# A change to a kernel

A Trainium2 kernel in Tile. Each change is traced through the code before it is run; then its result is given, and at the end why.

## The inputs

From the reference program:

~~~python
D_MODEL = 1024
BATCH = 1
SEQ = 512
DEPTH = 2
GRID_W = 64
CTX_LEN = 256
N_MIXERS = 2
EPS = 1e-6
NA_HEADS = 16
NA_HEAD_DIM = D_MODEL // NA_HEADS
WIN_H = 8
WIN_W = 16
HG_HEADS = 8
HG_EXPAND = 128
HG_FDIM = HG_HEADS * HG_EXPAND
HG_HEAD_V = D_MODEL // HG_HEADS
CHUNK = 64
D_FF = -(-(8 * D_MODEL) // (3 * 256)) * 256
N_NA_LAYERS = (DEPTH + 1) // 2
N_HG_LAYERS = DEPTH // 2
ATT_PATTERNS = ((128, 1), (512, 4), (2048, 16))
N_ATT_GROUPS = 3
ATT_HEADS_PER_GROUP = 4
ATT_HEAD_DIM = 128
ATT_QKV = N_ATT_GROUPS * ATT_HEADS_PER_GROUP * ATT_HEAD_DIM
ATT_OUT = ATT_HEADS_PER_GROUP * ATT_HEAD_DIM
ATT_BLOCK = 128
RET_HEADS = 4
RET_QK_DIM = D_MODEL // RET_HEADS
RET_V_DIM = D_MODEL // RET_HEADS
RET_QK = RET_HEADS * RET_QK_DIM
RET_WIDTH = RET_HEADS * RET_V_DIM
RET_CHUNK = 128
ROPE_BASE = 10000.0
NEG_INF = -1e30
SPLIT_SIZES = (ATT_QKV, ATT_QKV, ATT_QKV, ATT_OUT, RET_QK, RET_QK, RET_WIDTH, RET_WIDTH, D_MODEL, D_MODEL)
IN_WIDTH = sum(SPLIT_SIZES)
def setup_inputs(seed=0):
    out = dict(first_inputs(seed))
    for name, value in second_inputs(seed + 1).items():
        if name != "x":
            out[name + "_2"] = value
    return out
def setup_inputs(seed=0):
    import zlib
    import numpy as np
    out = dict(_drawn_inputs(seed))
    spreads = {}
    factors = {'norm1_g': 5.918,
     'norm2_g': 2.892,
     'na_q_gain': 8.0,
     'na_k_gain': 8.0,
     'na_rpb': 6.495,
     'hg_lower': 4.837,
     'hg_norm_g': 7.287,
     'norm_w_2': 8.0,
     'b_ada_2': 8.0,
     'ret_gn_w_2': 27.793,
     'final_norm_w_2': 33.733}
    for name, (base, spread) in spreads.items():
        noise = np.random.default_rng([zlib.crc32(name.encode()), seed]).standard_normal(out[name].shape)
        drawn = base * np.exp(spread * noise) if base else spread * noise
        out[name] = jnp.asarray(drawn.astype(out[name].dtype))
    for name, factor in factors.items():
        out[name] = (out[name] * factor).astype(out[name].dtype)
    return out
~~~

## The kernel

This version passes the check below. Parts that the changes do not touch are left out, as marked.

~~~python
import math
from contextlib import ExitStack, nullcontext
import numpy as np
import concourse.bass as bass
import concourse.tile as tile
from concourse import mybir
F32 = mybir.dt.float32
F32R = mybir.dt.float32r
BF = mybir.dt.bfloat16
I32 = mybir.dt.int32
U8 = mybir.dt.uint8
AF = mybir.ActivationFunctionType
OP = mybir.AluOpType
AX = mybir.AxisListType
D = 1024
KT = 8
EPS = 1e-6
NEG = -1e30
LAT, CTX = 512, 256
FF = 2816
GW, ROWS = 64, 8
KBASE = (0, 8, 24, 32)
BOFF = (16, 8, 8, 0)
BVAR = (0, 1, 1, 2)
# ... lines 25 to 34 left out
for _ in range(4):
# ... lines 36 to 40 left out
class Acts:
# ... lines 42 to 45 left out
    def row(self, k):
        return [x[:, k, :] for x in self.lat]
    def crow(self, k):
        return [x[k // 4][:, k % 4, :] for x in self.ctx]
    def tok(self, k, t):
        if t < 4:
            return [x[:, k, t * 128:(t + 1) * 128] for x in self.lat]
        return [x[k // 4][:, k % 4, (t - 4) * 128:(t - 3) * 128] for x in self.ctx]
class Prog:
    def __init__(self, ctx, tc, I, out, upto=None, dump=None):
        self.ctx, self.tc, self.nc, self.I, self.out = ctx, tc, tc.nc, I, out
        self.upto, self.dump = upto, dump or {}
        P = lambda name, **k: ctx.enter_context(tc.tile_pool(name=name, **k))
        self.sb = P("sb", bufs=1)
        self.dr = P("dr", bufs=1, space=bass.MemoryType.DRAM)
# ... lines 61 to 63 left out
        self.rows = {}
        self.pending = []
        self.nstat = 0
        self.nacc = 3
    held = ()
    def psum(self):
        return self.tc.tile_pool(name="ps", bufs=1, reuse_waits="tile", space=bass.MemoryType.PSUM)
    def x4(self, name="x"):
        return self.sb.tile([128, 1024], F32, name=name, tag="x4", bufs=6)
    def t2(self, name="t", n=512, dt=F32):
        return self.sb.tile([128, n], dt, name=name, tag="t2", bufs=6)
    def tt(self, tag, bufs, n=512, dt=F32):
        return self.tp.tile([128, n], dt, name=tag, tag=tag, bufs=bufs)
    def acc(self, n=512):
        return self.ps.tile([128, n], F32, name="pacc", tag="acc", bufs=self.nacc)
    def weights(self, srcs, kt, own=None):
        nc = self.nc
        n = sum(s.shape[2] for s in srcs)
        parts = []
        step, big = 512 // n, 1024 // n
        for k in range(0, kt, step):
            if k % big == 0:
                raw = self.sb.tile([128, big, n], F32, name="wraw", tag="wraw", bufs=3)
# ... lines 87 to 96 left out
                hi = self.sb.tile([128, step, n], F32R, name="whi", tag="whi", bufs=6)
# ... lines 98 to 105 left out
    def wcols(self, w, c0, n, k0=0, kt=KT):
        return w[k0 * 128:(k0 + kt) * 128, c0:c0 + n].rearrange("(k p) n -> p k n", p=128)
    def mm3(self, out, lh, rh, first, last):
        nc = self.nc
        nc.tensor.matmul(out, lh[0], rh[0], start=first, stop=False)
        nc.tensor.matmul(out, lh[0], rh[1], start=False, stop=False)
        self.lastmm = nc.tensor.matmul(out, lh[1], rh[0], start=False, stop=last)
    def rsqrt(self, ss, scale, n, name="rs"):
        V = self.nc.vector
        t, r, u = (self.sb.tile([128, n], F32, name=name + x, tag="rs" + x, bufs=4) for x in "mru")
        V.tensor_scalar(t, ss, scale, EPS, op0=OP.mult, op1=OP.add)
        V.tensor_scalar(u.bitcast(I32), t.bitcast(I32), 1, None, op0=OP.logical_shift_right)
        V.tensor_scalar(r.bitcast(I32), u.bitcast(I32), -1.0, float(0x5f3759df), op0=OP.mult, op1=OP.add)
        for _ in range(3):
# ... lines 120 to 141 left out
    def setup(self):
        nc, sb, I = self.nc, self.sb, self.I
        self.cols = sb.tile([128, NCOL], F32, name="cols")
        nc.sync.dma_start(self.cols, I["cols"])
        self.idf = sb.tile([128, 128], F32, name="idf")
# ... lines 147 to 152 left out
        nc.vector.tensor_scalar(self.ones, self.idf, 0.0, 1.0, op0=OP.mult, op1=OP.add)
# ... lines 154 to 164 left out
    def ada_first(self):
        nc, sb, ps = self.nc, self.sb, self.ps
        cc = self.cc = sb.tile([128, 8, 2], F32, name="cc")
        nc.vector.tensor_copy(cc[:, :, 0], self.cact[:, 0, :])
        nc.vector.tensor_copy(cc[:, :, 1], self.cact[:, 1, :])
        sel = sb.tile([128, 2, 2], F32, name="sel")
        nc.gpsimd.memset(sel, 0.0)
        for v in range(2):
            nc.gpsimd.memset(sel[:, v, v:v + 1], 1.0)
        w = self.I["ada_w"][0]
        rows = self.tp.tile([2, 8, 256], F32, name="adarows")
        later = []
        for c in range(8):
            halves = []
            for h in range(2):
                raw = self.tp.tile([128, 4, 256], F32, name="araw", tag="araw", bufs=12)
                nc.sync.dma_start(raw, self.wcols(w, c * 256, 256, 4 * h, 4))
                halves.append(raw)
            raw = lambda k: halves[k // 4][:, k % 4, :]
            out = lambda c, pm: nc.scalar.activation(rows[:, c, :], pm, AF.Copy)
            if c in (1, 3, 5):
                accs = []
                for v in range(2):
                    acc = self.tp.tile([128, 256], F32, name="gacc", tag="gacc", bufs=4)
                    nc.vector.tensor_scalar(acc, raw(0), cc[:, 0, v:v + 1], None, op0=OP.mult)
                    for k in range(1, KT):
                        nc.vector.scalar_tensor_tensor(acc, raw(k), cc[:, k, v:v + 1], acc, op0=OP.mult, op1=OP.add)
                    accs.append(acc)
                later.append((c, accs))
                continue
            pm = ps.tile([2, 256], F32, name="pm", tag="s", bufs=2)
            for k in range(KT):
                nc.tensor.matmul(pm, cc[:, k, :], raw(k), start=(k == 0), stop=(k == KT - 1))
            out(c, pm)
            if c in (4, 6, 7):
                c, accs = later.pop(0)
                pm = ps.tile([2, 256], F32, name="pm", tag="s", bufs=2)
                for v in range(2):
                    nc.tensor.matmul(pm, sel[:, v, :], accs[v], start=(v == 0), stop=(v == 1))
                out(c, pm)
        pc = ps.tile([128, 16, 2], F32, name="pc", tag="s", bufs=2)
        for j in range(16):
            nc.tensor.transpose(pc[:, j, :], rows[:, j // 2, (j % 2) * 128:(j % 2 + 1) * 128], self.idf[0:2, 0:2])
        b = self.col("ada_b0")
        m = sb.tile([128, 2, 16], F32, name="m1")
        A = sb.tile([128, 2, 8], F32, name="A1")
        for v in range(2):
            nc.vector.tensor_add(m[:, v, :], pc[:, :, v], b[:, 0:16])
            nc.vector.scalar_tensor_tensor(A[:, v, :], m[:, v, 8:16], 1.0, self.col("n1_0"), op0=OP.add, op1=OP.mult)
        return A, m[:, :, 0:8]
    def mark(self, label):
        self.marks.append((int(self.nc.get_next_instruction_name().split("-")[1]), label))
def l0_mixer(S):
    with S.psum() as S.ps:
        with S.tc.tile_pool(name="l0s", bufs=1, reuse_waits="tile") as S.tp:
# ... lines 220 to 226 stand in the diff
        with S.tc.tile_pool(name="wo", side="right", bufs=1, reuse_waits="tile") as S.tp:
            l0_out(S)
def ffn(S, l, xs, xout, more):
    nc, sb, I = S.nc, S.sb, S.I
    nt = len(xs)
    n = 128 * nt
    hT = Acts(S, nt == 6)
    for v in range(nt // 3):
        room = iter(("araw", "araw", "gate", "gate"))
        norm_block(S, xs[4 * v:4 * v + 4], *mod_cols(S, "sh2", "sc2", f"n2_{l}", l, v), (hT.row, hT.crow)[v],
                   lambda: halves(S.tp.tile([128, D], F32, name="xn", tag=next(room), bufs=2)),
                   (("au", 4), ("out", 2)) if v == 0 else (("out", 2),))
    wi, wo = I["ffn_w_in"][l], I["ffn_w_out"][l]
    fp, ps = S.tp, S.ps
    gts = []
    jobs = [j for wn, ll, p, vv in more for j in gemv_jobs(S, fp, wn, ll, p, vv, ps, ("gv", 1))]
    every = (len(jobs) + 18) // 19
    late = (1000, 300)[l]
    def dense(f):
        S.mark("ffn_in")
        W = S.weights([S.wcols(wi, f * 128, 128), S.wcols(wi, FF + f * 128, 128)], KT)
        out = [ps.tile([128, 512], F32, name="pau", tag="au", bufs=4) for _ in range(2)]
        for h, k in [(h, k) for k in range(KT) for h in range(2)] if f == 0 else \
                [(h, k) for h in range(2) for k in range(KT)]:
            w = [q[:, h * 128:(h + 1) * 128] for q in W(k)]
            S.mm3(out[h], w, hT.row(k), k == 0, k == KT - 1)
        if nt == 6:
            out.append(ps.tile([128, 512], F32, name="pc", tag="c", bufs=1))
            for h in range(2):
                for k in range(KT):
                    w = [q[:, h * 128:(h + 1) * 128] for q in W(k)]
                    S.mm3(out[2][:, h * 256:(h + 1) * 256], w, hT.crow(k), k == 0, k == KT - 1)
# ... lines 259 to 262 left out
    for gi, gn in enumerate(groups):
        gts = []
        for f in range(f0, f0 + gn):
# ... lines 266 to 270 left out
            if l == 0:
                gv = g[:, 0:512].rearrange("p (r c) -> p c r", r=ROWS)
                nc.vector.tensor_mul(gv, *[x.rearrange("p (c r) -> p c r", r=ROWS) for x in (sa[:, 0:512], pu)])
            else:
                nc.vector.tensor_mul(g[:, 0:512], sa[:, 0:512], pu)
            if nt == 6:
                nc.scalar.activation(sa[:, 512:768], pc[0][:, 0:256], AF.Silu)
                nc.vector.tensor_mul(g[:, 512:768], sa[:, 512:768], pc[0][:, 256:512])
            gh = fp.tile([128, n], F32R, name="gh", tag="gh", bufs=7)
            gl = fp.tile([128, n], F32R, name="gl", tag="gl", bufs=7)
            nc.scalar.activation(gh, g, AF.Copy)
# ... lines 282 to 289 stand in the diff
            gates = [gate_bcast(S, "g2", l, v) for v in range(2 if nt == 6 else 1)]
        last = gi == len(groups) - 1
        Ws = []
        def out_tile(i, h):
            S.mark("ffn_out")
            p = ps.tile([128, 512], F32, name="po", tag="out", bufs=2)
            sl = slice(i * 128, (i + 1) * 128)
            for k in range(gn):
                S.mm3(p, [q[:, sl] for q in gts[k]], Ws[h](k), k == 0, k == gn - 1)
            residual_add(S, ys[i], p, gates[i // 4], h * 512, 512)
        cols = lambda h: S.weights([S.wcols(wo, h * 512, 512, f0, gn)], gn)
# ... lines 301 to 305 left out
        else:
            for h in range(2):
                Ws.append(cols(h))
                for i in range(nt):
                    out_tile(i, h)
        f0 += gn
    return ys
def l0_ffn(S):
    nc = S.nc
    scr = S.dr.tile([LAT, D], F32, name="grid_x")
    for t in range(4):
        nc.sync.dma_start(grid_rows(scr, t), S.xs[t])
    def xout(t):
        if t >= 4:
            return S.xs[t]
# ... lines 321 to 327 stand in the diff
def l1_ffn(S):
    more = [("w_ada_2", l, p, (2,)) for l in range(2) for p in PARTS["w_ada_2"]]
    with S.psum() as S.ps, S.tc.tile_pool(name="ffn", side="right", bufs=1, reuse_waits="tile") as S.tp:
        S.xs = ffn(S, 1, S.xs, lambda t: S.xs[t], more)
PARTS = {"ada_w": ("sh1", "sc1", "g1", "sh2", "sc2", "g2"), "w_ada_2": ("sh", "sc", "g")}
def gemv_jobs(S, pool, wname, layer, part, vecs, ps, tag):
    nc = S.nc
    i = PARTS[wname].index(part)
    w = S.I[wname][layer]
    bias = S.I[{"ada_w": "ada_b", "w_ada_2": "b_ada_2"}[wname]]
    for v in vecs:
        S.rows[part, layer, v] = S.dr.tile([1, D], F32, name=f"row_{part}_{layer}_{v}")
    def step(c):
        S.mark(f"gemv {part}{layer}")
        p0 = S.tc.cur_priority
        S.tc.cur_priority = p0 + S.late
        c0 = i * D + c * 256
        halves = []
        for h in range(2):
            raw = pool.tile([128, 4, 256], F32, name="araw", tag="araw", bufs=2)
            nc.sync.dma_start(raw, S.wcols(w, c0, 256, 4 * h, 4))
            halves.append(raw)
        for v in vecs:
            acc = pool.tile([128, 256], F32, name="gacc", tag="gacc", bufs=1)
            for k in range(KT):
                r, cv = halves[k // 4][:, k % 4, :], S.cact[:, v, k:k + 1]
                if k == 0:
                    nc.vector.tensor_scalar(acc, r, cv, None, op0=OP.mult)
                else:
                    nc.vector.scalar_tensor_tensor(acc, r, cv, acc, op0=OP.mult, op1=OP.add)
            a2 = pool.tile([128, 2, 256], F32R, name="gacc2", tag="gacc2", bufs=4)
            nc.scalar.activation(a2[:, 0, :], acc, AF.Copy)
            nc.vector.tensor_sub(a2[:, 1, :], acc, fr(a2[:, 0, :]))
            S.pending.append((a2, bias[layer:layer + 1, c0:c0 + 256], S.rows[part, layer, v][:, c * 256:(c + 1) * 256],
# ... lines 362 to 396 stand in the diff
    p0 = S.tc.cur_priority
    with S.tc.issue_after(after):
        while S.pending:
            two = [S.pending.pop(0) for _ in S.pending[:2]]
            n = 256 * len(two)
            S.mark("gemv sum")
            S.tc.cur_priority = two[0][3]
            b, r = [pool.tile([1, 512], F32, name=x, tag=x, bufs=1) for x in ("modb", "modrow")]
            pg = ps.tile([128, 512], F32, name="pg", tag=tag[0], bufs=tag[1])
            for i, (a2, bias, _, _) in enumerate(two):
                sl = slice(i * 256, i * 256 + 256)
                nc.sync.dma_start(b[:, sl], bias)
                for j in range(2):
                    nc.tensor.matmul(pg[:, sl], S.ones, a2[:, j, :], start=(j == 0), stop=(j == 1))
            nc.vector.tensor_add(r[:, 0:n], b[:, 0:n], pg[0:1, 0:n])
            for i, x in enumerate(two):
                nc.sync.dma_start(x[2], r[:, i * 256:i * 256 + 256])
    S.tc.cur_priority = p0
def gate_bcast(S, part, layer, v, pool=None, tag="gate", bufs=2):
    g = (pool or S.tp).tile([128, D], F32, name="gate", tag=tag, bufs=bufs)
    r = S.rows[part, layer, v]
    S.nc.sync.dma_start(g, bass.AP(tensor=r.tensor, offset=r.offset, ap=[[0, 128], [1, D]]))
    return g
def mod_cols(S, sh, sc, g, layer, v):
    nc, sb = S.nc, S.sb
    m = sb.tile([128, 2, KT], F32, name="modc", tag="modc", bufs=4)
    for j, part in enumerate((sc, sh)):
        r = S.rows[part, layer, v]
        nc.sync.dma_start(m[:, j, :], bass.AP(tensor=r.tensor, offset=r.offset, ap=[[1, 128], [128, KT]]))
    A = sb.tile([128, KT], F32, name="modA", tag="modA", bufs=4)
    nc.vector.scalar_tensor_tensor(A, m[:, 0, :], 1.0, S.col(g), op0=OP.add, op1=OP.mult)
    return A, m[:, 1, :]
def residual_add(S, x, p, gate, c0, n):
    nc = S.nc
    t = S.t2("rt", n)
    nc.vector.tensor_mul(t, p, gate[:, c0:c0 + n])
    nc.vector.tensor_add(x[:, c0:c0 + n], x[:, c0:c0 + n], t)
def out_product(S, w, tok, xs, gates, own, tags, after=None):
    slots = [i for i in tags for _ in range(i[1])]
    bank = lambda i: S.ps.tile([128, 512], F32, name="pw", tag=slots[i % len(slots)][0], bufs=slots[i % len(slots)][1])
    nt = len(xs)
    ps = [bank(t) for t in range(nt)]
    for k in range(0, KT, 2):
        W = S.weights([S.wcols(w, 0, 512, k, 2)], 2)
        for j in range(2):
            for t in range(nt):
                S.mm3(ps[t], tok(k + j, t), W(j), k + j == 0, k + j == KT - 1)
    for t in range(nt):
        residual_add(S, xs[t], ps[t], gates[t // 4], 0, 512)
    W = S.weights([S.wcols(w, 512, 512)], KT, own)
# ... lines 447 to 455 left out
def norm_block(S, xs, A, sh, rows, room, banks, hold=(), both=False, split=True):
    nc, ps = S.nc, S.ps
# ... lines 458 to 471 left out
        S.held = [acts[i] for i in hold]
    slots = [i for i in banks for _ in range(i[1])]
    pts = []
    for k in range(KT):
# ... lines 476 to 488 left out
        else:
            nc.vector.tensor_scalar(h32, pt, A[:, k:k + 1], sh[:, k:k + 1], op0=OP.mult, op1=OP.add)
# ... lines 491 to 495 left out
def grid_rows(ap, t):
    return bass.AP(tensor=ap.tensor, offset=ap.offset + 16 * t * D, ap=[[D, 16], [GW * D, ROWS], [1, D]])
def l0_out(S):
    nc, sb, ps, I = S.nc, S.sb, S.ps, S.I
    xs = []
    for t in range(6):
        x = S.x4()
        nc.sync.dma_start(x, grid_rows(I["x"][0], t) if t < 4 else I["ctx"][0, (t - 4) * 128:(t - 3) * 128, :])
        xs.append(x)
    gates = [gate_bcast(S, "g1", 0, v) for v in range(2)]
    S.mark("w_o")
    out_product(S, I["na_w_o"][0], S.oR.tok, xs, gates, ("oh", "ol", 8), (("acc", 2), ("s", 2), ("pt", 2)))
    S.xs = xs
def l0_start(S):
    nc, sb, ps, I = S.nc, S.sb, S.ps, S.I
    xs = []
    xg = I["x"][0].rearrange("(r c) d -> c r d", r=ROWS)
    for t in range(4):
        x = S.x4()
        nc.sync.dma_start(x, bass.AP(tensor=xg.tensor, offset=xg.offset + 16 * t * D,
                                     ap=[[D, 16], [GW * D, ROWS], [1, D]]))
        xs.append(x)
    A, sh = S.ada_first()
    for t in range(2):
        x = S.x4()
        nc.sync.dma_start(x, I["ctx"][0, t * 128:(t + 1) * 128, :])
        xs.append(x)
    hT = Acts(S, True)
    for v in range(2):
        norm_block(S, xs[4 * v:4 * v + 4], A[:, v, :], sh[:, v, :], (hT.row, hT.crow)[v],
                   lambda: halves(S.tp.tile([128, D], F32, name="xn", tag="xn", bufs=4)),
                   (("pt", 2), ("acc", 2)) if v == 0 else (("pt", 2),), both=True)
    return hT
def na_heads(S, na, hT, jobs):
    nc, sb, ps, I = S.nc, S.sb, S.ps, S.I
    mask = na.tile([128, 3, 256], BF, name="namask")
    nc.gpsimd.dma_start(mask, I["na_mask"])
    gain = na.tile([128, 2, 64], F32, name="gain")
    for j in range(2):
        src = I["na_k_gain" if j else "na_q_gain"]
        nc.sync.dma_start(gain[:, j, :], bass.AP(tensor=src.tensor, offset=src.offset, ap=[[0, 128], [1, 64]]))
# ... lines 537 to 545 stand in the diff
    chunks = [("qk", 0), ("v", 0)]
    for g in range(4):
        chunks += [("qk", 2 * g + 1), ("v", g + 1), ("qk", 2 * g + 2)]
    chunks = [c for c in chunks if c not in (("v", 4), ("qk", 8))]
    for i, (kind, j) in enumerate(chunks):
        if kind == "v":
            v_feed(S, F, na, hT, w, j, V)
        else:
            qk_feed(S, F, na, hT, w, j, gain, QK)
        if 0 < i < len(chunks) - 1:
            for n in range(NA_JOBS[i] if jobs else 0):
# ... lines 557 to 562 stand in the diff
            tail += x[0]
    units = F.sequence()
    total = sum(u[0] for u in units)
    done = 0.0
    def fill(goal):
        nonlocal done
        while units and done + units[0][0] / 2 <= goal:
            done += units[0][0]
            units.pop(0)[1]()
    cells = [(h, b) for h in range(16) for b in range(6)]
    st = {}
    fill(NA_HEAD)
    with S.tc.manual_schedule(engines=NA_ENG):
        fill(NA_HEAD + NA_AHEAD)
        rate = (total - tail - done) / NA_STEPS
        base = done
        def upto(x):
            fill(base + rate * x if x < NA_STEPS else total - tail + tail * (x - NA_STEPS) / (95 - NA_STEPS) + 0.01)
        cell = lambda x: cells[x] if 0 <= x < 96 else None
        for g in range(-1, 100):
# ... lines 583 to 585 left out
            if cell(g + 1):
                h, b = cells[g + 1]
                assert S.nturn[h // 2] == 12, (g, h)
                if b == 0:
                    wide = na.tile([128, 384], F32, name="wide", tag="wide", bufs=2)
                    nc.sync.dma_start(wide, I["rpb_w"][h])
                    st["wide"] = wide
                st[g + 1] = {}
                na_scores(S, na, st, g + 1, h, b, QK[h // 2][h % 2], mask)
            if cell(g - 3):
                na_store(S, st.pop(g - 3), *cells[g - 3], oT)
            upto(g + NA_S[0])
            if cell(g - 1):
                na_turn(S, st[g - 1], *cells[g - 1])
            if cell(g + 1):
                na_max(S, st[g + 1], *cells[g + 1])
            upto(g + NA_S[1])
            if cell(g + 1):
                na_exp(S, st[g + 1], *cells[g + 1])
            if cell(g - 2):
                h = cells[g - 2][0]
                assert cells[g - 2][1] or len(V[h // 4][1]) == 3, g
                na_values(S, st[g - 2], *cells[g - 2], V[h // 4])
            if cell(g - 1):
                na_copy(S, st[g - 1], *cells[g - 1])
            if 84 <= g < 91:
                split_rows(S, S.oR, oT, g - 84)
            upto(g + NA_S[2])
            if cell(g + 1):
                na_scale(S, st[g + 1])
            upto(g + 1)
        fill(1e9)
    split_rows(S, S.oR, oT, 7)
NA_ENG = {mybir.EngineType.PE, mybir.EngineType.DVE}
# ... lines 620 to 626 stand in the diff
NA_VB = 18
NA_S = (0.25, 0.6, 1.0)
class Feed:
    def __init__(self):
        self.units, self.late, self.t = [], [], 0.0
    def pe(self, cost, fn):
        self.units.append((self.t, len(self.units), cost, fn))
        self.t += cost
    def then(self, lag, fn, cost=0.0):
        self.late.append((self.t + lag, len(self.units) + len(self.late), cost, fn))
    def sequence(self):
        out, late = [], sorted(self.late, key=lambda x: x[:2])
        for t, _, cost, fn in self.units:
            while late and late[0][0] <= t:
                out.append(late.pop(0)[2:])
            out.append((cost, fn))
        return out + [x[2:] for x in late]
def feed_weights(S, F, src, me):
    def load(h):
        raw = me["raw", h] = S.sb.tile([128, 4, 256], F32, name="wraw", tag="wraw", bufs=3)
        o = 0
        for x in src:
            S.nc.sync.dma_start(raw[:, :, o:o + x.shape[2]], x[:, 4 * h:4 * h + 4, :])
            o += x.shape[2]
    def high(j):
        S.mark("wsplit")
        hi = S.sb.tile([128, 2, 256], F32R, name="whi", tag="whi", bufs=6)
        lo = S.sb.tile([128, 2, 256], F32R, name="wlo", tag="wlo", bufs=6)
        me[j] = hi, lo
        S.nc.scalar.activation(hi, me["raw", j // 2][:, 2 * (j % 2):2 * (j % 2) + 2, :], AF.Copy)
    def low(j):
        S.mark("wsplit")
        S.nc.vector.tensor_sub(me[j][1], me["raw", j // 2][:, 2 * (j % 2):2 * (j % 2) + 2, :], fr(me[j][0]))
    for h in range(2):
        F.then(NA_W[0], lambda h=h: load(h))
    for j in range(4):
        F.then(NA_W[1 + j], lambda j=j: high(j))
        F.then(NA_W[1 + j] + NA_WL, lambda j=j: low(j))
# ... lines 665 to 667 left out
def v_feed(S, F, na, hT, w, g, V):
    nc, ps = S.nc, S.ps
    me = {}
    W = feed_weights(S, F, [S.wcols(w, 2 * D + g * 256, 256)], me)
    V[g] = [None] * 6, []
# ... lines 673 to 696 left out
def qk_feed(S, F, na, hT, w, pr, gain, QK):
    nc, ps = S.nc, S.ps
    me = {}
    W = feed_weights(S, F, [S.wcols(w, pr * 128, 128), S.wcols(w, D + pr * 128, 128)], me)
# ... lines 701 to 743 left out
    def turn(tt, u, hh):
        S.mark(f"turn t{tt}")
        if tt + u + hh == 0:
            QK[pr] = [na.tile([128, 3, LAT + CTX], F32R, name="qk", tag="qk", bufs=4) for _ in range(2)]
        sl = slice((2 * tt + u) * 128, (2 * tt + u + 1) * 128)
# ... lines 749 to 751 left out
        nc.scalar.activation(QK[pr][hh][:, :, sl], fr(pt), AF.Copy)
        S.nturn[pr] = S.nturn.get(pr, 0) + 1
    for tt in range(3):
        for u in range(2):
            for kh in range(4):
                F.pe(0.64, lambda a=(tt, u, kh): unit(*a))
        for lag, fn in zip(NA_LAGS, (gains, sums, norm, highs, lows)):
            F.then(lag, lambda a=(fn, tt): a[0](a[1]))
        for u in range(2):
            for hh in range(2):
                F.then(NA_LAGS[5] + NA_GAP * (2 * u + hh), lambda a=(tt, u, hh): turn(*a), 0.2)
def split_rows(S, oR, oT, pr):
    nc = S.nc
    S.mark("osplit")
    for ts, (hi, lo) in ((range(4), oR.row(pr)), (range(4, 6), oR.crow(pr))):
        pt = S.acc(128 * len(ts))
        for i, t in enumerate(ts):
            nc.tensor.transpose(pt[:, i * 128:(i + 1) * 128], oT[t][:, pr * 128:(pr + 1) * 128], S.idf)
        nc.scalar.activation(hi, pt, AF.Copy)
        nc.vector.tensor_sub(lo, pt, fr(hi))
def na_scores(S, na, st, g, h, b, qk, mask):
    nc, ps, sb = S.nc, S.ps, S.sb
# ... lines 774 to 778 left out
    for j in range(2):
        kk = qk[:, 1 + j, :]
        if lat:
            k0 = KBASE[b] * 8
            rhs = bass.AP(tensor=kk.tensor, offset=kk.offset + k0, ap=[kk.ap[0], [LAT - k0, 2], [1, 256]])
        else:
            rhs = kk[:, LAT:]
        nc.tensor.matmul(s, q, rhs, start=(j == 0), stop=(j == 1))
    me = st[g]
    me.update(s=s, p=S.t2("p", n), mx=sb.tile([128, 4], F32, name="mx", tag="mx", bufs=7))
    if lat:
# ... lines 790 to 801 stand in the diff
def na_exp(S, me, h, b):
    S.mark(f"att{h}.{b}")
    S.nc.scalar.activation(me["p"], me["s"], AF.Exp, scale=-1.0, bias=me["mx"][:, 2:3], accum_out=me["mx"][:, 3:4])
def na_scale(S, me):
    S.mark("attscale")
    r = me["mx"][:, 3:4]
    S.nc.vector.reciprocal(r, r)
def na_turn(S, me, h, b):
    nc = S.nc
    S.mark(f"att{h}.{b}")
    nk = 4 if b < 4 else 2
    pt = S.ps.tile([128, nk, 128], F32, name="pt", tag="pt", bufs=2)
    for j in range(nk):
        nc.tensor.transpose(pt[:, j, :], me["p"][:, j * 128:(j + 1) * 128], S.idf)
    me["pt"] = pt
def na_copy(S, me, h, b):
# ... lines 818 to 820 left out
    me["pT"] = pT = S.t2("pT", nk * 128).rearrange("p (a b) -> p a b", a=nk)
    if b % 2:
        nc.scalar.activation(pT, pt, AF.Copy)
    else:
        nc.vector.tensor_copy(pT, pt)
def na_values(S, me, h, b, V):
# ... lines 827 to 829 left out
    vt, vs = V
# ... lines 831 to 842 left out
def view(t, off, dims):
    return bass.AP(tensor=t.tensor, offset=t.offset + off, ap=[t.ap[0]] + [list(d) for d in dims])
def l1_mixer(S):
    nc, sb, I = S.nc, S.sb, S.I
    S.nacc = 2
    with S.psum() as S.ps:
        hT = Acts(S, True)
        with S.tc.tile_pool(name="hgn", side="right", bufs=1, reuse_waits="tile") as S.tp:
            for v in range(2):
# ... lines 852 to 855 left out
                if v == 0:
                    W = S.weights([S.wcols(I["hg_w_in"][0], D, 256)], KT)
        S.xs = S.xs[:4]
        with S.tc.tile_pool(name="hg", bufs=1, reuse_waits="tile") as S.tp:
# ... lines 860 to 862 left out
        with S.tc.tile_pool(name="hgo", side="right", bufs=1, reuse_waits="tile") as S.tp:
            hg_out(S)
def hg_heads(S, hT, W):
    nc, sb, hp, I = S.nc, S.sb, S.tp, S.I
# ... lines 867 to 871 left out
    for pr in range(4):
        V = hg_v(S, hT, w, pr, W)
# ... lines 874 to 876 left out
        on = []
# ... lines 878 to 882 left out
    S.oR = oR = Acts(S, False)
# ... lines 884 to 891 left out
def hg_v(S, hT, w, pr, W):
    S.mark("hg_v")
    nc = S.nc
    if pr:
        W = S.weights([S.wcols(w, D + pr * 256, 256)], KT)
    vt = []
    if pr == 0:
        for t in range(2):
            vt.append(S.tp.tile([128, 2, 256], F32, name="v", tag="v", bufs=6))
        ps = [S.ps.tile([128, 256], F32, name="pv", tag=tag, bufs=2) for tag in ("acc", "acc", "lv", "lv")]
# ... lines 902 to 915 left out
def hg_qg(S, hT, w, c0, tag):
    nc = S.nc
    S.mark("hg_qg")
    W = S.weights([S.wcols(w, c0, 256)], KT)
# ... lines 920 to 930 left out
def hg_head(S, hT, w, h, V, lb, om, masks, q, reads):
    nc, sb, hp, ps = S.nc, S.sb, S.tp, S.ps
# ... lines 933 to 935 left out
    W = S.weights([S.wcols(w, (4 - d) * D + h * 128, 128) for d in range(2)], KT)
# ... lines 937 to 949 left out
        for sl, pp in ((slice(0, 512), p), (slice(512, 768), pcd)):
# ... lines 951 to 1001 left out
    for i0 in range(0, 10, 4):
        part = order[i0:i0 + 4]
# ... lines 1004 to 1030 left out
    nc.vector.tensor_reduce(ss, sq, axis=AX.X, op=OP.add)
    rs = S.rsqrt(ss, 1.0 / 128, 4)
    on = S.tt("on", 2).rearrange("p (a b) -> p a b", a=4)
# ... lines 1034 to 1044 left out
    nc, sb, I = S.nc, S.sb, S.I
# ... lines 1046 to 1048 left out
QA, KA, VA, ZA, QR, KR, VR, ZR, GA, GR = (0, 1536, 3072, 4608, 5120, 6144, 7168, 8192, 9216, 10240)
def b2_tables(S):
    nc, tp, I = S.nc, S.tp, S.I
    S.bmask = tp.tile([128, 512], BF, name="bmask")
    nc.gpsimd.dma_start(S.bmask, I["at_mask"])
    cs = S.x4(name="cossin")
    S.cos, S.sin = cs[:, 0:LAT], cs[:, LAT:]
    S.mark("tables")
    p0 = S.tc.cur_priority
    S.tc.cur_priority = p0 + 3000
    pi = S.t2("pos", LAT, I32)
    src = I["positions_2"]
    nc.sync.dma_start(pi, bass.AP(tensor=src.tensor, offset=src.offset, ap=[[0, 128], [1, LAT]]))
# ... lines 1062 to 1065 left out
    for scale in (1024.0, 1.0):
        k = S.t2("turns")
        nc.vector.tensor_scalar(k, a, 1.0 / (2 * math.pi * scale), big, op0=OP.mult, op1=OP.add)
        nc.vector.tensor_scalar(k, k, big, None, op0=OP.subtract)
        for c in TWO_PI:
            nc.vector.scalar_tensor_tensor(a, k, -c * scale, a, op0=OP.mult, op1=OP.add)
# ... lines 1072 to 1074 left out
    nc.vector.tensor_scalar(c, c, -1.0, math.pi / 2, op0=OP.mult, op1=OP.add)
    nc.scalar.activation(c, c, AF.Sin)
    nc.scalar.activation(a, a, AF.Sin)
    S.tc.cur_priority = p0
def b2(S):
    with S.psum() as S.ps, S.tc.tile_pool(name="b2", bufs=1, reuse_waits="tile") as S.tp:
        S.nacc = 3
# ... lines 1082 to 1085 left out
def b2_norm(S, l):
    mods = mod_cols(S, "sh", "sc", f"nw_{l}", l, 2)
    H = Acts(S, False)
    scr = S.dr.tile([LAT, D], F32, name=f"x_{l}")
    for t in range(4):
        S.nc.sync.dma_start(scr[t * 128:(t + 1) * 128, :], S.xs[t])
    room = iter((("Ah", 3), ("Al", 3)) * 3 + (("z", 2),) * 2)
    norm_block(S, S.xs, *mods, H.row,
               lambda: [S.tp.tile([128, LAT], F32, name="xn", tag=t, bufs=n) for t, n in (next(room), next(room))],
               (("acc", 3), ("t", 1)), HOLD_B2 if l == 0 else ())
    return H, scr
def dense(S, W, H, j):
    p = S.acc()
    for k in range(KT):
        S.mm3(p, [x[:, j * 128:(j + 1) * 128] for x in W(k)], H.row(k), k == 0, k == KT - 1)
# ... lines 1101 to 1106 stand in the diff
            for t in range(4):
                S.mm3(ps[t], H.tok(k, t), W(k), k == 0, k == KT - 1)
        for t in range(4):
            S.nc.scalar.activation(V[0][:, t, :], ps[t], AF.Copy)
        return V[0]
    for t2 in range(2):
        p = S.acc()
# ... lines 1114 to 1121 stand in the diff
        if parts:
            S.nc.vector.tensor_sub(V[1][:, sl, :], p, fr(V[0][:, sl, :]))
    return V if parts else V[0]
def part_tiles(S, which, bufs=4):
    return [S.tp.tile([128, LAT], F32R, name=which + x, tag=which + x, bufs=bufs) for x in "hl"]
def b2_layer(S, l):
    I = S.I
    w = I["w_in_2"][l]
    H, scr = b2_norm(S, l)
    if l == 0:
        b2_tables(S)
    yA, early = [], []
    vs = lambda h, g: dense_v(S, S.weights([S.wcols(w, VA + g * 512 + h * 128, 256)], KT), H, classes=(g > 0),
                              rows=(h + g == 0))
    nexts = (lambda: [b2_qk(S, H, w, 1, g) for g in (0, 1)], lambda: [vs(2, 0)] + [b2_qk(S, H, w, 2, g) for g in (0, 1)],
             lambda: [b2_qk(S, H, w, 3, g) for g in (0, 1)],
             lambda: [b2_rotated(S, H, w, 0, x, c) for x, c in (("q", QR), ("k", KR))])
    V = None
    for h in range(4):
        if h % 2 == 0:
            S.mark("b2_v")
            V = [early.pop(0)] if early else [vs(h, 0)]
            V += [vs(h, g) for g in (1, 2)]
            yA.append([S.x4(name="yA").bitcast(F32R).rearrange("p (a n) -> p a n", a=2) for _ in range(2)])
        early = b2_attend(S, H, w, h, V, [y[:, h % 2, :] for y in yA[-1]], early, nexts[h])
    yR, finish = [], None
    for h in range(4):
        y, finish = b2_retain(S, H, w, l, h, early if h == 0 else [], finish)
# ... lines 1150 to 1152 left out
    M = b2_merge(S, H, w, l, ya, yR)
    b2_out(S, l, M, scr)
def b2_qk(S, H, w, h, g):
    nc = S.nc
    S.mark("b2_qk")
    W = S.weights([S.wcols(w, QA + g * 512 + h * 128, 128), S.wcols(w, KA + g * 512 + h * 128, 128)], KT)
    out = []
    for j, name in enumerate("qk"):
        p = dense(S, W, H, j)
        hi, lo = parts = part_tiles(S, name)
        if g:
            p = p.rearrange("p (j r) -> p r j", r=4)
            hi, lo = [x.rearrange("p (r j) -> p r j", r=4) for x in parts]
        nc.scalar.activation(hi, p, AF.Copy)
# ... lines 1167 to 1169 left out
def b2_attend(S, H, w, h, V, y, first, between):
    nc, ps, tp, sb = S.nc, S.ps, S.tp, S.sb
# ... lines 1172 to 1176 left out
    c0 = (h % 2) * 128
    sc = 128 ** -0.5
    X = tp.tile([128, 2, 2, 4, 2], F32, name="stats", tag="stats", bufs=2)
    nm = tp.tile([128, 2, 4], F32, name="bnm", tag="bnm", bufs=2)
    P = [[], []]
    for lay in range(2):
        for i in range(4):
            S.mark("b2_att")
            s = ps.tile([128, 512], F32, name="s", tag="s", bufs=2)
            if lay == 0:
# ... lines 1187 to 1190 left out
                s, mask = s[:, 0:n], S.bmask[:, 256 - n:256]
                pr = lambda x: x[:, 0:n]
            else:
# ... lines 1194 to 1197 left out
                s, mask = pr(s)[:, :, i % 2 * 128:i % 2 * 128 + 128], pr(S.bmask[:, 256:512])
# ... lines 1199 to 1201 left out
            if i % 2 == 0:
                both = tp.tile([128, 512], F32, name="P", tag="yh", bufs=8)
# ... lines 1204 to 1261 left out
def b2_rotated(S, H, w, h, name, c0):
    nc = S.nc
    S.mark("b2_rqk")
    W = S.weights([S.wcols(w, c0 + h * 256, 256)], KT)
# ... lines 1266 to 1277 left out
def b2_retain(S, H, w, l, h, early, before):
    nc, ps, tp, sb, I = S.nc, S.ps, S.tp, S.sb, S.I
    if h % 2 == 0:
        S.decay = S.x4(name="decay")
# ... lines 1282 to 1288 left out
    V = dense_v(S, S.weights([S.wcols(w, VR + h * 256, 256)], KT), H, parts=True)
    S.mark("b2_zr")
    W = S.weights([S.wcols(w, ZR + h * 256, 256)], KT)
# ... lines 1292 to 1314 left out
    for i0 in (0, 2):
        o = ps.tile([128, 2, 256], F32, name="o", tag="o", bufs=2)
        st = tp.tile([128, 2, 6], F32, name="st", tag="st", bufs=2)
# ... lines 1318 to 1326 left out
        on = S.t2("on")
# ... lines 1328 to 1331 left out
    def finish():
        S.mark("b2_ret")
        gn = S.col(f"gn_{l}")
        for i0, on in zip((0, 2), ons):
# ... lines 1336 to 1340 left out
            for f in range(2):
                sl = slice(i0 * 128, i0 * 128 + 256)
# ... lines 1343 to 1348 left out
def b2_merge(S, H, w, l, ya, yR):
    nc, tp, I = S.nc, S.tp, S.I
    M = []
    for j in range(8):
        S.mark("b2_merge")
        W = S.weights([S.wcols(w, GA + j * 128, 128), S.wcols(w, GR + j * 128, 128)], KT)
# ... lines 1355 to 1373 left out
    nc, I = S.nc, S.I
    S.xs = []
# ... lines 1376 to 1380 left out
    after = b2_final(S) if l == 1 else None
# ... lines 1382 to 1384 left out
def b2_final(S):
# ... lines 1386 to 1388 left out
    nc.sync.dma_start(g, bass.AP(tensor=src.tensor, offset=src.offset, ap=[[0, 128], [1, D]]))
    def tile(t):
        S.mark("final")
        x = S.xs[t]
        y = S.tp.tile([128, LAT], F32, name="sq", tag="Ah", bufs=3)
        r = S.row_rstd(x, [y, y])
        for i in range(2):
            sl = slice(i * 512, i * 512 + 512)
            nc.vector.scalar_tensor_tensor(x[:, sl], x[:, sl], r, g[:, sl], op0=OP.mult, op1=OP.mult)
            nc.sync.dma_start(S.out[0, t * 128:(t + 1) * 128, sl], x[:, sl])
    return tile
def build(ctx, tc, I, out, upto=None, dump=None):
    S = Prog(ctx, tc, I, out, upto, dump)
# ... lines 1402 to 1404 left out
        if S.upto and S.upto[0] in ("na", phase.__name__):
            break
    return S
def _columns(inp):
    c = lambda a: np.ascontiguousarray(np.asarray(a, np.float32).reshape(-1, 128).T)
    parts = [c(inp["c"]), c(inp["c_ctx"]), c(inp["c_2"]), c(inp["ada_b"][0]), c(inp["ada_b"][1]),
# ... lines 1411 to 1414 left out
    return np.ascontiguousarray(np.concatenate(parts, axis=1))
# ... lines 1416 to 1421 left out
        for row in range(8):
            out[:, c, row] = z[:, 7 - row:15 - row, 16 - c - 1:16 - c - 1 + 48].transpose(0, 2, 1)
    return np.ascontiguousarray(out.reshape(r.shape[0], 128, 384))
def _na_mask():
    m = np.full((16, 8, 3, 32, 8), -NEG, np.float32)
    for v, b in enumerate((0, 1, 3)):
        for c in range(16):
            col = 16 * b + c
            st = min(max(col - 8, 0), 48) - KBASE[b]
# ... lines 1431 to 1436 left out
def _theta():
    half = 128
# ... lines 1439 to 1442 left out
    return np.where(np.concatenate(ok, axis=1), 0.0, NEG).astype(np.float32)
# ... lines 1444 to 1461 left out
def kernel(**inputs):
# ... lines 1463 to 1466 left out
    I = {k: nc.dram_tensor(k, v.shape, mybir.dt.from_np(v.dtype), kind="ExternalInput").ap()
# ... lines 1468 to 1474 left out
~~~

## The check

Each version is built for the chip and then run in the instruction-level simulator with its race detector on. The run must end, and the outputs must be finite and agree with the reference within bounds. A version can fail by a data race, a semaphore race, a deadlock, NaN or inf, wrong values, a read of memory that it has not written, or a refusal by the build. The simulator fills memory that was never written with NaN and refuses most reads of bytes that still belong to an earlier tile. Tile gives a tile its slot at its first write; tiles of one tag take their slots in the order in which the code first writes them, while other ready work may be reordered; a deadlock over slots is found when the kernel is built.

## Change 1, to the kernel above

~~~diff
--- before.py
+++ after.py
@@ -220,7 +220,8 @@
             hT = l0_start(S)
         with S.tc.tile_pool(name="na", bufs=1, reuse_waits="tile") as na:
             S.nacc = 2
-            jobs = [j for part in ("g1", "sh2", "sc2") for j in gemv_rows(S, na, "ada_w", 0, part, S.ps, ("gv", 1))]
+            S.gvpool = na
+            jobs = gemv_rows(S, "ada_w", 0, ("g1", "sh2", "sc2", "g2"))
             na_heads(S, na, hT, jobs)
         if S.upto and S.upto[0] == "na":
             return
@@ -282,8 +283,8 @@
             nc.vector.tensor_sub(gl, g, fr(gh))
             gts.append((gh, gl))
             gemv_flush(S, fp, ps, ("gv", 1), out_mm.ins)
-            S.late = 0 if f < 2 and more[0][2] == "g2" else late
-            for j in jobs[:2 if S.late == 0 else every]:
+            S.late = late
+            for j in jobs[:every]:
                 jobs.pop(0)()
         if ys is None:
             ys = [xout(t) for t in range(nt)]
@@ -321,7 +322,7 @@
         x = S.x4()
         nc.sync.dma_start(x, scr[t * 128:(t + 1) * 128, :])
         return x
-    more = [("ada_w", 0, "g2", (0, 1)), ("ada_w", 1, "sh1", (0, 1)), ("ada_w", 1, "sc1", (0, 1))]
+    more = [("ada_w", 1, "sh1", (0, 1)), ("ada_w", 1, "sc1", (0, 1))]
     more += [("ada_w", 1, p, (0,)) for p in ("g1", "sh2", "sc2", "g2")]
     with S.psum() as S.ps, S.tc.tile_pool(name="ffn", bufs=1, reuse_waits="tile") as S.tp:
         S.xs = ffn(S, 0, S.xs, xout, more)
@@ -362,35 +363,45 @@
                               S.tc.cur_priority))
         S.tc.cur_priority = p0
     return [lambda c=c: step(c) for c in range(4)]
-def gemv_rows(S, pool, wname, layer, part, ps, tag):
-    nc = S.nc
-    i = PARTS[wname].index(part)
+def gemv_rows(S, wname, layer, parts):
+    nc, ps = S.nc, S.ps
     w = S.I[wname][layer]
     bias = S.I[{"ada_w": "ada_b", "w_ada_2": "b_ada_2"}[wname]]
-    rows = S.dr.tile([2, D], F32, name=f"row_{part}_{layer}")
-    for v in range(2):
-        S.rows[part, layer, v] = rows[v:v + 1, :]
-    def half(me, c, h):
+    pg = ps.tile([128, 512], F32, name="pg", tag="gv", bufs=1)
+    nc.vector.memset(pg[:, 0:256], 0.0)
+    sel = S.sb.tile([128, 2], F32, name="sel4")
+    nc.vector.tensor_reduce(sel, S.idf.rearrange("p (j v) -> p v j", j=4)[:, 0:2, :], axis=AX.X, op=OP.add)
+    nc.vector.tensor_add(sel, sel, S.idf[:, 2:3].to_broadcast([128, 2]))
+    todo = []
+    def half(part, c, h):
         S.mark(f"gemv {part}{layer}")
-        c0 = i * D + c * 256
-        if h == 0:
-            me["p"] = ps.tile([128, 256], F32, name="pg", tag=tag[0], bufs=tag[1])
-        pg = me["p"]
-        raw = pool.tile([128, 4, 256], F32, name="araw", tag="araw", bufs=2)
+        c0 = PARTS[wname].index(part) * D + c * 256
+        raw = S.gvpool.tile([128, 4, 256], F32, name="araw", tag="araw", bufs=2)
         nc.sync.dma_start(raw, S.wcols(w, c0, 256, 4 * h, 4))
         for k in range(4):
-            nc.tensor.matmul(pg[0:2, :], S.cc[:, 4 * h + k, :], raw[:, k, :], start=(4 * h + k == 0),
-                             stop=(4 * h + k == 7))
+            nc.tensor.matmul(pg[32 * k:32 * k + 2, 0:256], S.cc[:, 4 * h + k, :], raw[:, k, :], start=(h == 0),
+                             stop=(h == 1))
         if h:
-            b = S.t2("modb", 256)[0:2, :]
-            nc.sync.dma_start(b, bass.AP(tensor=bias.tensor, offset=bias.offset + layer * 6 * D + c0,
-                                         ap=[[0, 2], [1, 256]]))
-            nc.vector.tensor_add(b, b, pg[0:2, :])
-            nc.sync.dma_start(rows[:, c * 256:(c + 1) * 256], b)
+            x = S.gvpool.tile([128, 256], F32, name="modx", tag="modx", bufs=1)
+            nc.scalar.activation(x, pg[:, 0:256], AF.Copy)
+            nc.sync.dma_start(x[2:3, :], bias[layer:layer + 1, c0:c0 + 256])
+            todo.append((part, c, x))
+    def total():
+        part, c, x = todo.pop(0)
+        S.mark(f"gemv {part}{layer}")
+        nc.tensor.matmul(pg[0:2, 256:512], sel, x, start=True, stop=True)
+        b = S.t2("modb", 256)[0:2, :]
+        nc.vector.tensor_copy(b, pg[0:2, 256:512])
+        nc.sync.dma_start(S.rows2[part][:, c * 256:(c + 1) * 256], b)
+    S.rows2 = {}
     out = []
-    for c in range(4):
-        me = {}
-        out.append([(1.7, lambda a=(me, c, h): half(*a)) for h in range(2)])
+    for part in parts:
+        rows = S.rows2[part] = S.dr.tile([2, D], F32, name=f"row_{part}_{layer}")
+        for v in range(2):
+            S.rows[part, layer, v] = rows[v:v + 1, :]
+        for c in range(4):
+            out.append(([(0.5, total)] if out else []) + [(0.55, lambda a=(part, c, h): half(*a)) for h in range(2)])
+    out[-1].append((0.5, total))
     return out
 def gemv_flush(S, pool, ps, tag, after):
     nc = S.nc
@@ -537,9 +548,9 @@
     nc.vector.tensor_scalar(gain[:, 0, :], gain[:, 0, :], -0.125, None, op0=OP.mult)
     w = I["na_w_qkv"][0]
     S.oT = oT = [S.x4(name="oT") for _ in range(6)]
-    S.bias = [na.tile([128, 512], F32, name=f"bias{j}") for j in range(2)]
-    for x in S.bias:
-        nc.gpsimd.memset(x[:, 256:], 0.0)
+    both = na.tile([128, 768], F32, name="bias")
+    nc.gpsimd.memset(both[:, 256:512], 0.0)
+    S.bias = [(both[:, o:o + 256], view(both, o, ([step, 2], [1, 256]))) for o, step in ((0, 256), (512, -256))]
     QK, V = {}, {}
     S.nturn = {}
     F = Feed()
@@ -557,6 +568,7 @@
                 for x in jobs.pop(0):
                     F.pe(*x)
     tail = 0.0
+    F.t += 9.0
     for j in jobs:
         for x in j:
             F.pe(*x)
@@ -620,7 +632,7 @@
 NA_LAGS = (0.3, 0.8, 2.6, 3.0, 3.8, 5.2)
 NA_GAP = 1.0
 NA_TAIL = 6
-NA_JOBS = (0, 0, 0, 0, 1, 0, 0, 0, 1, 0, 0, 0, 0)
+NA_JOBS = (0, 0, 0, 0, 1, 1, 0, 1, 1, 0, 1, 0, 0)
 NA_STEPS = 75
 NA_AHEAD = 9.5
 NA_HEAD = 31.5
@@ -790,12 +802,13 @@
         if b == 0 or BVAR[b] != BVAR[b - 1]:
             S.bias.reverse()
             o = BOFF[b] * 8
-            nc.gpsimd.tensor_sub(S.bias[0][:, 0:256], mask[:, BVAR[b], :], st["wide"][:, o:o + 256])
-        me["bias"] = S.bias[0]
+            nc.gpsimd.tensor_sub(S.bias[0][0], mask[:, BVAR[b], :], st["wide"][:, o:o + 256])
+        me["bias"] = S.bias[0][1]
 def na_max(S, me, h, b):
     V, s, mn = S.nc.vector, me["s"], me["mx"][:, 2:3]
     S.mark(f"att{h}.{b}")
     if b < 4:
+        s = s.rearrange("p (a b) -> p a b", a=2)
         V.tensor_tensor_reduce(s, s, me["bias"], 1.0, -NEG, OP.add, OP.min, mn)
     else:
         V.tensor_reduce(mn, s, axis=AX.X, op=OP.min)
@@ -1101,6 +1114,20 @@
     return p
 def dense_v(S, W, H, classes=False, parts=False, rows=False):
     V = [S.sb.tile([128, 4, 256], F32R if parts else F32, name="V", tag="hC", bufs=4) for _ in range(1 + parts)]
+    if classes:
+        d = S.dr.tile([LAT, 256], F32, name=f"v_{S.nstat}")
+        S.nstat += 1
+        vn = S.x4(name="vn").rearrange("p (t c) -> p t c", t=4)
+        for t2 in range(2):
+            p = S.acc()
+            for u in range(2):
+                for k in range(KT):
+                    S.mm3(p[:, u * 256:(u + 1) * 256], H.tok(k, 2 * t2 + u), W(k), k == 0, k == KT - 1)
+            sl = slice(2 * t2, 2 * t2 + 2)
+            S.nc.scalar.activation(vn[:, sl, :], p.rearrange("p (a b) -> p a b", a=2), AF.Copy)
+            S.nc.sync.dma_start(d[256 * t2:256 * t2 + 256, :].rearrange("(t p) c -> p t c", p=128), vn[:, sl, :])
+        S.nc.sync.dma_start(V[0], d.rearrange("(j r) c -> j r c", r=4))
+        return V[0]
     if rows:
         ps = [S.ps.tile([128, 256], F32, name="pv", tag=tag, bufs=2) for tag in "ssoo"]
         for k in range(KT):
@@ -1114,8 +1141,7 @@
         for u in range(2):
             t = 2 * t2 + u
             for k in range(KT):
-                lh = [x[:, t::4] for x in H.row(k)] if classes else H.tok(k, t)
-                S.mm3(p[:, u * 256:(u + 1) * 256], lh, W(k), k == 0, k == KT - 1)
+                S.mm3(p[:, u * 256:(u + 1) * 256], H.tok(k, t), W(k), k == 0, k == KT - 1)
         p = p.rearrange("p (a b) -> p a b", a=2)
         sl = slice(2 * t2, 2 * t2 + 2)
         S.nc.scalar.activation(V[0][:, sl, :], p, AF.Copy)
~~~

### Trace

1. The hunks in order.
   - l0_mixer: one `gemv_rows` call for four parts, with `S.gvpool = na`.
   - ffn: the special case for `g2` goes, `every` jobs per f.
   - l0_ffn: `g2` leaves `more`.
   - gemv_rows: one PSUM tile `pg` [128,512] in `gv`, quadrant partial sums, `sel4`, `modx`, a DRAM row tile per part, and a separate `total`.
   - na_heads: one [128,768] bias tile replaces two of 512; `F.t += 9.0`; NA_JOBS goes from 2 to 5 embedded jobs.
   - na_scores and na_max: bias through a two-dimension view, one with step -256.
   - dense_v: the class form goes through `vn` (x4) and a DRAM tile `d`.

2. Does `pg` fit, and can its groups destroy each other? 512 fp32 are 2048 bytes, one bank; `gv` has one buffer as before. In `half`, k = 0..3 writes partitions 0-1, 32-33, 64-65, 96-97, columns 0:256. These are four quadrants, and the Trainium skill's PSUM page makes the zero region bank times written quadrants. So k=1 with `start=(h == 0)` leaves quadrant 0 alone. With h=1 each quadrant adds its second product: k and 4+k, eight terms in all. The start partitions are the column tiles that page and the TensorE page allow.

3. `total` writes `pg[0:2, 256:512]` with `start=True`, which clears quadrant 0's bits for columns 0:256 too. Can it fall between h=0 and h=1? Job 0 is [half0, half1]; a middle job is [total of the previous chunk, half0, half1]; job 15 ends with an extra total. `F.pe` keeps list order, and `sequence` inserts only late items of other feeds. Could the scheduler reorder them? The first job follows chunk i=4. Before it, qk chunks 0, 1, 2 alone cost 3·24·0.64 = 46, above NA_HEAD = 31.5, so the jobs lie inside `manual_schedule` for PE. The group is never split.

4. What does the ACT copy of all 128 partitions read? `nc.vector.memset(pg[:, 0:256], 0.0)` writes every row; matmuls replace only two rows per quadrant; bit clearing leaves data. Rows 2-31 and their like stay 0. Columns 256:512 are read only in rows 0:2, after `total` wrote them. No unwritten byte is read.

5. Arithmetic of `total`. `idf` viewed "p (j v) -> p v j" with j=4 gives v of 32; the slice [128,2,4], reduced over j, gives 1 where p % 32 == v. Adding column 2 of the identity puts 1 at p=2 for both v. Then out[v] = x[v]+x[32+v]+x[64+v]+x[96+v]+x[2]. x[2] is the bias row that the DMA puts over a zero after the activation, a tracked overlap in the same tile. Both outputs get one bias, as the old step-0 DMA did. All operands are fp32, and the reduce is fp32 on the Vector engine.

6. Can `modx` with one buffer be overtaken, or close a cycle? half1 writes x and pushes to `todo`; the next unit, total, pops and reads it; only the next half1 needs the slot. For the last chunk the appended total pops entry 16 of 16. Its chain is PE halves, ACT copy, DMA, PE total, DVE copy, DMA out, with no edge back. The next half0 in the bank waits for the DVE read through the bank tracking between engines. `b` in `t2` is written at once and released by its DMA.

7. Rows and consumers: `S.rows2 = {}` is set before the loop, and the closures run later. Each DRAM tile has a name per part. `S.rows["g2", 0, v]` is set in l0_mixer before ffn calls `gate_bcast(S, "g2", l, v)`. In ffn 0 the jobs are 6 parts times 4 = 24, `every` = 42 // 19 = 2, and 22 f tiles offer 44 places. ffn 1 has 24 as before. The rows all get made.

8. Bias view: the tile holds A at 0:256, zeros at 256:512, B at 512:768. View A is offset 0, step 256: A then zeros. View B is offset 512, step -256: B then zeros. `s` viewed as [128,2,256] pairs column 0:256 with the mask bias and 256:512 with zeros, as before. Does a negative step break a rule? It is a later dimension inside the row, and the SBUF page describes a measured Vector read with a backward step; the lowest element is 256, in the tile. The closing fact is overlap tracking of the range. Nothing printed says it mishandles a sign.

9. Space: `na` loses 4096-3072 = 1024 bytes and gains `modx` 1024; `sb` gains a small column pair.

10. Feed: sequence indices stay under 13 (i at most 10, with 12 chunks). Five jobs cost 0.55·2·5+0.5·4 = 7.5 against 6.8 before. The shift of 9.0 exceeds the last turn lag, 5.2+3 = 8.2, so qk turns precede the tail jobs and are placed by step 75, while pair 7 is needed at g=83. The earlier pairs' assertion depends on unit costs in omitted v_feed lines; the extra job at i=10 moves pair 6 earlier relative to the end.

11. dense_v: token 256·t2+128·u+p goes to `d`; V[0][j, r] reads row 4j+r. The old weights `x[:, t::4]` put token t+4j on partition j, class t: equal. Both halves are written to DRAM before the tracked read of `d`. PSUM use of `acc` is unchanged: u=1's start comes after u=0 has finished its sum.

12. Does `vn` overfill x4, with six slots? At h=0: cossin, then two vn, then two yA. At h=2: cossin and two yA hold three; two vn take two; the two new yA need one vn back, which returns when its DMAs to `d` end. Those DMAs depend on nothing later. Retain then holds cossin, four yA and decay: six. `vn` must follow cossin's first write, at low priority, but the tables need only inputs and `t2`. The old residual tiles leave once normed and stored. No cycle appears.

13. Weighing: the riskiest new access is the start flag of `total` in the bank shared with the partial sums, closed by the list order total, half0, half1 under manual PE order. Next are the backward view and the unseen feed costs, neither with a shown fault. The forecast is that the version passes.

Verdict before the run: it passes the check (chance of passing: 77 in 100).

### Result

The version passed the check. It also gave the right result on a Trainium2 chip.

## Why change 1 passed

A near version deadlocked:

~~~text
DeadlockException: Deadlock detected!
Tile x_7456 (needed by I-7457, InstDMACopy from kernel.py::515) is waiting for a slot of tag 'x4' of pool 'sb' (bufs=6); all of that tag's slots are held by oT_489, oT_490, oT_491, oT_492, oT_493, oT_494.
Tile wide_5715 (needed by I-5716, InstDMACopy from kernel.py::604) is waiting for a slot of tag 'wide' (without tag= or offset=, a tile's tag is its name) of pool 'na' (bufs=2); all of that tag's slots are held by wide_4928, wide_5311.
Tile modx_4766 (needed by I-4768, InstActivation from kernel.py::387) is waiting for a slot of tag 't2' of pool 'sb' (bufs=6); all of that tag's slots are held by modb_2570, modb_4765, modx_2571, pT_4756, p_4634, p_4708.
[cut]
~~~

From that version to this one (the hunks that bear on the fault; 3 others are left out):

~~~diff
--- before.py
+++ after.py
@@ -382,14 +383,14 @@
                              stop=(h == 1))
         if h:
-            b, x = S.t2("modb", 256)[0:2, :], S.t2("modx", 256)
-            nc.sync.dma_start(b, bass.AP(tensor=bias.tensor, offset=bias.offset + layer * 6 * D + c0,
-                                         ap=[[0, 2], [1, 256]]))
+            x = S.gvpool.tile([128, 256], F32, name="modx", tag="modx", bufs=1)
             nc.scalar.activation(x, pg[:, 0:256], AF.Copy)
-            todo.append((part, c, b, x))
+            nc.sync.dma_start(x[2:3, :], bias[layer:layer + 1, c0:c0 + 256])
+            todo.append((part, c, x))
     def total():
-        part, c, b, x = todo.pop(0)
+        part, c, x = todo.pop(0)
         S.mark(f"gemv {part}{layer}")
         nc.tensor.matmul(pg[0:2, 256:512], sel, x, start=True, stop=True)
-        nc.vector.tensor_add(b, b, pg[0:2, 256:512])
+        b = S.t2("modb", 256)[0:2, :]
+        nc.vector.tensor_copy(b, pg[0:2, 256:512])
         nc.sync.dma_start(S.rows2[part][:, c * 256:(c + 1) * 256], b)
     S.rows2 = {}
@@ -400,7 +401,5 @@
             S.rows[part, layer, v] = rows[v:v + 1, :]
         for c in range(4):
-            out.append([(0.55, lambda a=(part, c, h): half(*a)) for h in range(2)])
-            if len(out) > 1:
-                out[-1].append((0.5, total))
+            out.append(([(0.5, total)] if out else []) + [(0.55, lambda a=(part, c, h): half(*a)) for h in range(2)])
     out[-1].append((0.5, total))
     return out
@@ -634,5 +633,5 @@
 NA_GAP = 1.0
 NA_TAIL = 6
-NA_JOBS = (0, 0, 0, 0, 2, 0, 0, 0, 2, 0, 0, 0, 0)
+NA_JOBS = (0, 0, 0, 0, 1, 1, 0, 1, 1, 0, 1, 0, 0)
 NA_STEPS = 75
 NA_AHEAD = 9.5
~~~

The weakest place was how long the gemv temporaries live across `half` and `total`. In the near version, `half1` took both `modb` and `modx` from `t2` (`bufs=6`), the tag that `p` and `pT` also use. Each job after the first then ran `half0, half1, total`, where `total` finished the previous chunk. An old pair was therefore still live when the next pair asked for slots.

The message shows this: `modx_4766` waits for `t2`, held by `modb_2570`, `modx_2571`, `modb_4765` and three attention tiles. The ids fit the old pair being the one left over from the two jobs after chunk 4. The full cycle is not printed. Likely `total`, which frees the old pair, comes behind the waiting activation because both use bank `pg`. PE's manual order then holds the attention work that would free `p` and `pT`.

Here `modx` has its own tag in `S.gvpool`. `b = S.t2("modb", 256)[0:2, :]` is taken only inside `total` and is freed by its output DMA. `([(0.5, total)] if out else [])` puts the old total before the next halves. No gemv temporary holds a `t2` slot from one job to the next, and the single `modx` slot is read before its next write. The deciding rule is Tile's slot rule, stated in the check and shown by the message.

The trace in hindsight. Step 6 decided it: private `modx`, late `b`, `total` before the next `half1`. One phrase in it is false: "the next unit, total". For the five embedded jobs the next job's `total` follows only after the next chunk's units, for example 2·3·4 = 24 PE units of the qk chunk at i=5; `modx` stays live throughout, which its own tag makes harmless. Recounted and correct: 46.08, 7.5 against 6.8, 8.2, 42 // 19 = 2, 1024 bytes. Step 10 rested on left-out `v_feed` costs, and steps 8 and 12 on tracking and lifetimes partly unprinted; the passing run settles these for this build. The correct chip output shows no harm there from the backward view of step 8.

To carry over. When deferred work in a manually ordered feed carries tiles from one job to a later one, count the slots of their shared tag at the next job's first write, and check that the releasing instruction comes before that write.
